# A change to a kernel

A Trainium2 kernel in Tile. Each change is traced through the code before it is run; then its result is given, and at the end why.

## The inputs

From the reference program:

~~~python
D_MODEL = 1024
BATCH = 1
SEQ = 256
DEPTH = 2
GRID_W = 64
CTX_LEN = 256
HEAD_DIM = 64
A_HEADS = 8
A_KV_HEADS = 2
B_HEADS = 8
NB_KH_MAX = 8
NB_KW = 16
C_HEADS = 16
C_KV_HEADS = 2
C_WINDOW = 128
Q_BLOCK = 128
D_FF = 2816
CONV_W = 3
ROPE_THETA = 10000.0
LN_EPS = 1e-5
RMS_EPS = 1e-6
NEG = -1e30
DN_ALPHA = (2 * DEPTH) ** 0.25
DN_BETA = (8 * DEPTH) ** -0.25
N_EVEN = (DEPTH + 1) // 2
N_ODD = DEPTH // 2
A_Q = A_HEADS * HEAD_DIM
A_KV = A_KV_HEADS * HEAD_DIM
B_W = B_HEADS * HEAD_DIM
EVEN_IN = A_Q + 2 * A_KV + 3 * B_W
EVEN_MIX = A_Q + B_W
C_Q = C_HEADS * HEAD_DIM
C_KV = C_KV_HEADS * HEAD_DIM
ODD_IN = C_Q + 2 * C_KV
ODD_MIX = C_Q
CHUNK = 64
EPS = 1e-6
MLA_HEADS = 6
MLA_Q_RANK = 256
MLA_KV_RANK = 128
MLA_NOPE = 64
MLA_ROPE = 32
MLA_V = 64
DIFF_HEADS = 6
DIFF_QK = 32
DIFF_V = 2 * DIFF_QK
CH_HEADS = 4
CH_HD = 64
CH_LEFT = 8
CH_BAND = (CH_LEFT + 1) * CHUNK
REL_MAX = 256
N_REL = REL_MAX + CHUNK
MLA_WIDTH = MLA_HEADS * MLA_V
DIFF_WIDTH = DIFF_HEADS * DIFF_V
def setup_inputs(seed=0):
    out = dict(first_inputs(seed))
    for name, value in second_inputs(seed + 1).items():
        if name != "x":
            out[name + "_2"] = value
    return out
def setup_inputs(seed=0):
    import zlib
    import numpy as np
    out = dict(_drawn_inputs(seed))
    spreads = {}
    factors = {'ev_q_gain': 8.0,
     'ev_k_gain': 8.0,
     'ev_rpb': 8.0,
     'od_sink': 8.0,
     'ffn_conv_b': 6.391,
     'attn_norm_2': 4.201,
     'mla_q_norm_2': 8.0,
     'mla_kv_norm_2': 6.359,
     'diff_norm_2': 32.078,
     'mla_out_norm_2': 23.999,
     'chunk_out_norm_2': 26.579,
     'ffn_norm_2': 7.429,
     'ffn_conv_b_2': 6.984,
     'final_norm_2': 26.992}
    for name, (base, spread) in spreads.items():
        noise = np.random.default_rng([zlib.crc32(name.encode()), seed]).standard_normal(out[name].shape)
        drawn = base * np.exp(spread * noise) if base else spread * noise
        out[name] = __import__('jax').numpy.asarray(drawn.astype(out[name].dtype))
    for name, factor in factors.items():
        out[name] = (out[name] * factor).astype(out[name].dtype)
    return out
~~~

## The kernel

This version passes the check below. Parts that the changes do not touch are left out, as marked.

~~~python
import math
from contextlib import ExitStack
import numpy as np
import concourse.bass as bass
import concourse.tile as tile
from concourse import mybir
from concourse._compat import with_exitstack
F32 = mybir.dt.float32
F32R = mybir.dt.float32r
I32 = mybir.dt.int32
AF = mybir.ActivationFunctionType
ALU = mybir.AluOpType
AX = mybir.AxisListType
P = 128
DM = 1024
KC = 8
DFF = 2816
NFF = 22
ALPHA = 4.0 ** 0.25
# ... lines 20 to 23 left out
    half = 32
# ... lines 25 to 32 left out
    first = np.zeros((128, 416), np.float32)
# ... lines 34 to 53 left out
def kernel_body(ctx: ExitStack, tc: tile.TileContext, I, out, dbg=None):
    nc = tc.nc
    dbg = dbg or {}
    const = ctx.enter_context(tc.tile_pool(name="const", bufs=1))
    stream = ctx.enter_context(tc.tile_pool(name="stream", bufs=1))
    stat = ctx.enter_context(tc.tile_pool(name="stat", bufs=1))
    uid = [0]
    def nm(s):
        uid[0] += 1
        return f"{s}{uid[0]}"
    nwork = {}
    work_pool = [None, None]
    def work_phase(**bufs):
        if work_pool[0] is not None:
            work_pool[0].close()
        nwork.clear()
        nwork.update(bufs)
        work_pool[0] = ExitStack()
        work_pool[1] = work_pool[0].enter_context(tc.tile_pool(name=nm("work"), bufs=1, reuse_waits="tile"))
    def wtile(tag, shape, dt):
        return work_pool[1].tile([P] + list(shape), dt, tag=tag, bufs=nwork[tag], name=nm(tag))
    nbank = {}
    bank_pool = [None, None]
    def psum_phase(**bufs):
# ... lines 78 to 82 left out
        bank_pool[1] = bank_pool[0].enter_context(tc.tile_pool(
            name=nm("psum"), bufs=1, space=bass.MemoryType.PSUM, reuse_waits="tile"))
    ctx.callback(lambda: [p[0].close() for p in (work_pool, bank_pool) if p[0]])
    def bt(shape, dt=F32):
        return wtile("b", shape, dt)
    def mt(shape, dt=F32):
        return wtile("m", shape, dt)
    def sm(shape, dt=F32):
        return wtile("s", shape, dt)
    def at(shape, dt=F32R):
        return stream.tile([P] + list(shape), dt, tag="a", bufs=8, name=nm("a"))
    def xt():
        return stream.tile([P, DM], F32, tag="x", bufs=4, name=nm("x"))
    def st(n):
        return stat.tile([P, n], F32, tag="st", bufs=36, name=nm("st"))
    def pt(tag="t"):
        tag = "acc" if tag == "s" and nbank.get("s") == 0 else tag
        return bank_pool[1].tile([P, 512], F32, tag=tag, bufs=nbank[tag], name=nm("ps_" + tag))
    def attention_banks():
        psum_phase(acc=4, s=0, t=3, o=1)
    def ffn_banks():
        psum_phase(acc=4, t=4)
# ... lines 105 to 111 stand in the diff
        return ct(shape, dt, name, const1)
    DVE, ACT = mybir.EngineType.DVE, mybir.EngineType.Activation
    def ordered(*engines):
        return tc.manual_schedule(engines=set(engines))
    turn = [0]
    def ev(o, i, act=1, dve=1):
        turn[0] += 1
        if turn[0] % (act + dve) < act:
            nc.scalar.copy(o, i)
        else:
            nc.vector.tensor_copy(o, i)
    def TT(o, a, b, op, e=None):
        (e or nc.vector).tensor_tensor(o, a, b, op=op)
    def STT(o, a, s, b, op0, op1):
        nc.vector.scalar_tensor_tensor(o, a, s, b, op0=op0, op1=op1)
    def f(x):
        return x.bitcast(F32)
    def wraw(src, r0, nr, c0, w):
# ... lines 130 to 141 stand in the diff
            self.T, self.npk = T, 512 // T
            self.tiles = [at([self.npk, 2, T]) for _ in range((nkc + self.npk - 1) // self.npk)]
        def hi(self, kc, sl=slice(None)):
            return self.tiles[kc // self.npk][:, kc % self.npk, 0, sl]
        def lo(self, kc, sl=slice(None)):
            return self.tiles[kc // self.npk][:, kc % self.npk, 1, sl]
    def tok(t):
        return slice(t * P, (t + 1) * P)
    def prod_tok(act, nkc, src, c0, w, toks, use):
        per = max(1, min(nkc, 1024 // w))
        while nkc % per:
            per -= 1
        toks = list(toks)
        wts = {}
        for t0 in range(0, len(toks), 2):
            tt = toks[t0:t0 + 2]
            ps = {t: pt("acc") for t in tt}
            for k0 in range(0, nkc, per):
                if t0 == 0:
                    wts[k0] = wload(src, k0 * P, per, c0, w)
                hi, lo = wts[k0]
                prod_part(act, nkc, ps, k0, per, hi, lo, w)
            for t in tt:
                use(t, ps[t])
# ... lines 166 to 183 left out
    perm64 = kfirst[:, 256:384]
    selcol = kfirst[:, 384:416]
    def rsqrt(o, v):
        n = v.shape[-1]
        nc.gpsimd.tensor_tensor(o, v, nhalf if n == 1 else nhalf.to_broadcast([P, n]), op=ALU.pow)
    def tr(o, i, n=P):
        nc.tensor.transpose(o, i, ident[:n, :n])
# ... lines 191 to 196 left out
        src = I["x"] if t < 2 else I["ctx"]
        nc.gpsimd.dma_start(x, src[0, (t % 2) * P:(t % 2 + 1) * P, :])
        xin.append(x)
    cTw = c1([KC, 64], F32, "cTw")
# ... lines 201 to 217 left out
        p_ = pt()
# ... lines 219 to 222 left out
    adab = c1([96], F32, "adab")
    cols(adab, [r128(I["ada_b"], "l (k p) -> (l k) p")], 96)
    lncol = c1([64], F32, "lncol")
# ... lines 226 to 228 left out
    gates = c1([DM], F32, "gates")
    nc.gpsimd.memset(gates, 0.0)
    for l in range(2):
        for gi, kind in enumerate((2, 5)):
            r = 2 * (2 * l + gi)
            nc.gpsimd.dma_start(
                gates[r:r + 2, :], I["ada_b"][l:l + 1, kind * DM:(kind + 1) * DM].to_broadcast([2, DM]))
# ... lines 236 to 269 stand in the diff
        nc.vector.tensor_copy(sel, selcol[:, r:r + 1].to_broadcast([P, P]))
        g = bt([DM])
        for half in range(2):
            p_ = pt()
            nc.tensor.matmul(p_, sel, gates[:, half * 512:half * 512 + 512], start=True, stop=True)
            ev(g[:, half * 512:half * 512 + 512], p_)
        return g
    GB = c1([3, 2, 8, 2], F32, "GB")
    def make_gb(idx, lnrow, l, ks, kb):
        g_, b_ = lngc[:, lnrow, :], lnbc[:, lnrow, :]
        gb = g_.unsqueeze(2).to_broadcast([P, 8, 2])
        bb = b_.unsqueeze(2).to_broadcast([P, 8, 2])
        s1, sh = mcol[:, l, ks], mcol[:, l, kb]
        TT(GB[:, idx, 0], s1, gb, ALU.mult)
        TT(GB[:, idx, 1], s1, bb, ALU.mult)
        TT(GB[:, idx, 1], GB[:, idx, 1], sh, ALU.add)
    def to_actT(dst, pairs, affine, t0=0):
        def split(k2, tf):
            sl = slice(t0, t0 + 256)
            if dst.npk == 2:
                nc.scalar.copy(dst.tiles[k2][:, :, 0, :], tf)
                TT(dst.tiles[k2][:, :, 1, :], tf, f(dst.tiles[k2][:, :, 0, :]), ALU.subtract)
            else:
                for kk in range(2):
                    kc = 2 * k2 + kk
                    nc.scalar.copy(dst.hi(kc, sl), tf[:, kk])
                    TT(dst.lo(kc, sl), tf[:, kk], f(dst.hi(kc, sl)), ALU.subtract)
        last = None
        with ordered(DVE, ACT):
            for k2 in range(4):
                p_ = pt()
                pv = p_.rearrange("p (k t) -> p k t", k=2)
                for kk in range(2):
                    for i, x in enumerate(pairs):
                        kc = 2 * k2 + kk
                        tr(pv[:, kk, i * P:(i + 1) * P], x[:, kc * P:(kc + 1) * P])
                tf = sm([2, 256])
                for kk in range(2):
                    m, a = affine(2 * k2 + kk)
                    if kk == 0:
                        if a is None:
                            nc.scalar.mul(tf[:, kk], pv[:, kk], m)
                        else:
                            nc.scalar.activation(tf[:, kk], pv[:, kk], AF.Identity, bias=a, scale=m)
                    else:
                        if a is None:
                            nc.vector.tensor_scalar(tf[:, kk], pv[:, kk], m, None, op0=ALU.mult)
                        else:
                            nc.vector.tensor_scalar(tf[:, kk], pv[:, kk], m, a, op0=ALU.mult, op1=ALU.add)
                if last:
# ... lines 320 to 328 stand in the diff
                ada_chunk(*fillers.pop(0))
    xT = ActT(8, 512)
    for w in range(2):
        to_actT(xT, xin[2 * w:2 * w + 2],
                lambda kc, w=w: (mcol[:, 0, 1, kc, w:w + 1], mcol[:, 0, 0, kc, w:w + 1]), t0=256 * w)
    maskB = c1([256], F32, "maskB")
    nc.gpsimd.dma_start(maskB, I["k_once"][:, 0:256])
    maskW = c1([2, 256], F32R, "maskW")
    cm = ct([384], F32R, "cm")
    for dst, o, w in ((maskW.rearrange("p b k -> p (b k)"), 256, 512), (cm, 768, 384)):
        r_ = sm([w])
        nc.gpsimd.dma_start(r_, I["k_once"][:, o:o + w])
# ... lines 341 to 346 stand in the diff
        nc.scalar.mul(hi, src, scale)
        STT(lo, src, scale, f(hi), ALU.mult, ALU.subtract)
    def k_split(nh, src, scale):
        d, lo = sm([nh, 128], F32R), sm([nh * 64], F32R)
        nc.scalar.mul(d.rearrange("p h (a d) -> p h a d", a=2), src.unsqueeze(2).to_broadcast([P, nh, 2, 64]), scale)
        STT(lo.rearrange("p (h d) -> p h d", d=64), src, scale, f(d[:, :, 0:64]), ALU.mult, ALU.subtract)
        return d, lo
    def k_transposed(src, nh, kk_dst, klo_dst, scale=1.0):
        d, lo = k_split(nh, src, scale)
        p_ = pt()
        for i in range(nh):
            tr(p_[:, i * P:(i + 1) * P], f(d[:, i, :]))
        pv = p_.rearrange("p (h q) -> p h q", q=P)
        for dst, a, b in kk_dst:
            ev(dst, pv[:, a:b, :])
        p_ = pt()
        for i in range(nh // 2):
            tr(p_[:, i * P:(i + 1) * P], f(lo[:, i * P:(i + 1) * P]))
        ev(klo_dst, p_[:, 0:nh // 2 * P].rearrange("p (h q) -> p h q", q=P))
    def transposes(pd, nk, heads_n):
# ... lines 367 to 369 left out
        for h0 in range(0, heads_n, per):
            hs = list(range(h0, min(heads_n, h0 + per)))
# ... lines 372 to 382 left out
    def pv_pair(ops, col, pts, vs):
        nkb = pts[0].shape[1]
        for kb in range(nkb):
            for s in range(2):
                nc.tensor.matmul(ops[64 * s:64 * s + 64, col:col + P], vs(s, kb), pts[s][:, kb, :],
                                 start=(kb == 0), stop=(kb == nkb - 1))
    def o_to_tok(ops, npair, rs, dst):
        w = npair * P
        u = sm([512])
        ev(u[:, :w], ops[:, :w])
        p_ = pt()
        for i in range(npair):
# ... lines 395 to 416 stand in the diff
        sv = src.rearrange("p h (a b i) -> p h a b i", a=2, b=2)
        tv = tmp.rearrange("p h (a b i) -> p h a b i", a=2, b=2)
        sn = sinT[:, t, :].rearrange("p (a b i) -> p a b i", a=2, b=2)
        for b in range(2):
            TT(tv[:, :, :, b, :], sv[:, :, :, 1 - b, :],
               sn[:, :, b, :].unsqueeze(1).to_broadcast([P, nh, 2, 16]), ALU.mult, nc.gpsimd if b else nc.vector)
        TT(dst, src, c, ALU.mult)
        TT(dst, dst, tmp, ALU.add)
    W = I["ev_w_in"][0]
    vA = sm([4, 128])
# ... lines 427 to 472 stand in the diff
        rsum = st(2 * n)
# ... lines 474 to 491 stand in the diff
            for i in range(nh):
                j = (i % 2) * per + i // 2
                o = 2 * i0 + i
                nc.scalar.activation(pd[:, i, :], view(i), AF.Exp, bias=nmx[:, j:j + 1], accum_out=rsum[:, o:o + 1])
            pts = transposes(pd, nk, nh)
            for ip in range(per):
                pv_pair(ops, (i0 + ip) * P, pts[2 * ip:2 * ip + 2],
# ... lines 499 to 571 stand in the diff
        return g
    def ln_token(halves, xres, gate):
        tt = bt([DM])
        stats = stat.tile([P, 2, 6], F32, tag="bn", bufs=4, name=nm("bn"))
        for hh in range(2):
            sl = slice(hh * 512, hh * 512 + 512)
            TT(tt[:, sl], halves[hh], gate[:, sl], ALU.mult)
            STT(tt[:, sl], xres[:, sl], ALPHA, tt[:, sl], ALU.mult, ALU.add)
            nc.vector.bn_stats(stats[:, hh, :], tt[:, sl])
        mv = st(2)
        nc.vector.bn_aggr(mv, stats)
        ve = st(1)
        nc.vector.tensor_scalar(ve, mv[:, 1:2], 1e-5, None, op0=ALU.add)
        rs = st(1)
        rsqrt(rs, ve)
        nmr = st(1)
# ... lines 588 to 595 stand in the diff
        return r
    taps = ct([4, 176], F32, "taps")
    for li, (cw, cb, l) in enumerate((("ffn_conv_w", "ffn_conv_b", 0), ("ffn_conv_w", "ffn_conv_b", 1),
                                      ("ffn_conv_w_2", "ffn_conv_b_2", 0), ("ffn_conv_w_2", "ffn_conv_b_2", 1))):
        wr = r128(I[cw][l], "j (k p) -> (j k) p")
        cols(taps[:, li, 0:128], [wr[0:128, :]], 128)
        cols(taps[:, li, 128:176], [wr[128:132, :], r128(I[cb][l:l + 1], "o (k p) -> (o k) p")], 48)
    def ffn_up(li, T, act, wup, s, causal):
        nseg = T // 256
        npk = 512 // T
        tp = taps[:, li]
        accs = {}
        for nme, base in (("a", 0), ("g", DFF)):
# ... lines 609 to 614 left out
            acc = [sm([512]) for _ in range(2)] if T == 512 else [sm([512])]
            accs[nme] = acc
            for fb in range(2):
                for sg in range(nseg):
                    sl = slice(sg * 256, sg * 256 + 256)
                    for kc in range(8):
                        hi, lo = wt[kc // 4]
                        wh, wl = hi[:, kc % 4, fb * P:(fb + 1) * P], lo[:, kc % 4, fb * P:(fb + 1) * P]
# ... lines 623 to 648 left out
    def ffn(li, T, act, wup, wdn, causal, before_last=None, last=None):
# ... lines 650 to 676 left out
        hs = {}
# ... lines 678 to 696 left out
        def down_last(use):
            f0, f1 = parts[-1]
            wts = {(hf, f2): wload(wdn, f2 * P, 2, hf * 512, 512) for hf in range(2) for f2 in range(f0, f1, 2)}
            for pair in ((2, 3), (0, 1)):
                acc = {(t, hf): pt("acc") for t in pair for hf in range(2)}
                for (t, hf), o in acc.items():
                    for ff in range(f0, f1):
                        hi, lo = wts[hf, f0 + (ff - f0) // 2 * 2]
                        k, h = (ff - f0) % 2, hs[ff]
                        nc.tensor.matmul(o, h(0, t), hi[:, k, :], start=(ff == f0), stop=False)
                        nc.tensor.matmul(o, h(0, t), lo[:, k, :], start=False, stop=False)
                        nc.tensor.matmul(o, h(1, t), hi[:, k, :], start=False, stop=(ff == f1 - 1))
                use(pair, acc)
        for ip, (f0, f1) in enumerate(parts):
            for s in range(f0 // 2, f1 // 2):
                hs[2 * s], hs[2 * s + 1] = ffn_up(li, T, act, wup, s, causal)
            if ip == len(parts) - 1:
                down_last(lambda pair, acc: last(ysb, pair, acc))
                break
            down_part(ip)
            for f0_ in range(f0, f1):
                hs.pop(f0_)
# ... lines 719 to 737 stand in the diff
        nc.vector.bn_aggr(mv, bn)
        ve = st(1)
        nc.vector.tensor_scalar(ve, mv[:, 1:2], 1e-5, None, op0=ALU.add)
        rs = st(1)
        rsqrt(rs, ve)
        nmr = st(1)
# ... lines 744 to 766 stand in the diff
    x2 = []
    bns = [stat.tile([P, 2, 6], F32, tag="bn", bufs=4, name=nm("bn")) for _ in range(4)]
    def residual(ysb):
        for t in (2, 3, 0, 1):
            nc.gpsimd.tensor_tensor(ysb[t], ysb[t], g5[t // 2], op=ALU.mult)
            STT(ysb[t], x1[t], ALPHA, ysb[t], ALU.mult, ALU.add)
    def norm_pair(ysb, pair, acc):
        w = pair[0] // 2
        with ordered(DVE):
            for t in pair:
                for hf in range(2):
                    sl = slice(hf * 512, hf * 512 + 512)
# ... lines 779 to 783 left out
        to_actT(xT, [ysb[t] for t in pair],
                lambda kc: (GB[:, 1, 0, kc, w:w + 1], GB[:, 1, 1, kc, w:w + 1]), t0=256 * w)
        if w == 0:
            lg, lb = bcrow(I["ln_g"][0, 1:2, :]), bcrow(I["ln_b"][0, 1:2, :])
# ... lines 788 to 793 left out
    work_phase(wr=4, wh=5, wl=5, b=12, s=9)
# ... lines 795 to 797 left out
    W = I["od_w_in"][0]
    vv = sm([4, 128])
    kk1 = bt([2, 512], F32R)
    klo1 = sm([512], F32R)
    def use_kv(t, p_):
        e1 = sm([2, 64])
        nc.scalar.copy(e1, p_[:, 0:128].rearrange("p (h d) -> p h d", d=64))
        ev(vv[:, t, :], p_[:, 128:256])
        if t < 2:
            r = sm([2, 64])
            rope(r, e1, 2, t, sm)
            e1 = r
        k_transposed(e1, 2, [(kk1[:, :, tok(t)], 0, 2)], klo1[:, tok(t)].unsqueeze(1))
# ... lines 811 to 817 stand in the diff
        qg.append(qs)
        def use(t, p_):
            e1 = sm([8, 64])
            nc.scalar.copy(e1, p_.rearrange("p (h d) -> p h d", d=64))
            r = sm([8, 64])
            rope(r, e1, 8, t, sm)
            sq_ = bt([8, 128], F32R)
            stack_split(sq_, r, 8, 0.125, g == 0)
            for h0 in (0, 4):
                p2 = pt()
                for i in range(4):
                    tr(p2[:, i * P:(i + 1) * P], f(sq_[:, h0 + i, :]))
# ... lines 830 to 833 left out
    for g in range(2):
        qs = qg[g]
        hs = 64 * g
        for qb in range(2):
            ops = pt("o")
            rsum = st(8)
            for ip in range(4):
                pd = bt([2, 512])
# ... lines 842 to 851 left out
                TT(mx, mx, sk, ALU.max)
                nc.vector.tensor_scalar(nmx, mx, -1.0, None, op0=ALU.mult)
                for s in range(2):
                    nc.scalar.activation(pd[:, s, :], views[s], AF.Exp, bias=nmx[:, s:s + 1],
                                         accum_out=rsum[:, 2 * ip + s:2 * ip + s + 1])
                es = st(2)
                TT(es, sk, nmx, ALU.add)
                nc.scalar.activation(es, es, AF.Exp)
                TT(rsum[:, 2 * ip:2 * ip + 2], rsum[:, 2 * ip:2 * ip + 2], es, ALU.add)
                pts = transposes(pd, 512, 2)
# ... lines 862 to 876 stand in the diff
    for t in range(2):
        ln_finish(tts[t], bns[t])
        x1.append(ln_res(tts[t], lg, lb))
    to_actT(xT, tts, lambda kc: (GB[:, 2, 0, kc, 0:1], GB[:, 2, 1, kc, 0:1]))
    b2 = cl([54], F32, "b2")
# ... lines 882 to 902 left out
    c1 = 6.28125
# ... lines 904 to 937 left out
    for l in range(2):
        STT(nlam[:, l:l + 1], le[:, 2 * l + 1:2 * l + 2], -LI[l], le[:, 2 * l:2 * l + 1], ALU.add, ALU.subtract)
    GB2 = cl([2, 8], F32, "GB2")
    TT(GB2[:, 0], lngc[:, 3, :], b2[:, 0:8], ALU.mult)
    TT(GB2[:, 1], lnbc[:, 3, :], b2[:, 0:8], ALU.mult)
    ffn_banks()
    acc = ffn(1, 256, xT, I["ffn_w_up"][1], I["ffn_w_down"][1], False)
    g5 = bcast_gate(1, 1, 0)
    lg, lb = bcrow(I["ln_g"][1, 1:2, :]), bcrow(I["ln_b"][1, 1:2, :])
    x, xhat = [], []
    with ordered(DVE):
        for t in range(2):
# ... lines 950 to 956 stand in the diff
    to_actT(xT, xhat, lambda kc: (GB2[:, 0, kc:kc + 1], GB2[:, 1, kc:kc + 1]))
    for t in range(2):
        x.append(ln_res(xhat[t], lg, lb, nc.vector if t else nc.gpsimd))
    attention_banks()
    if "x3" in dbg:
        for t in range(2):
            nc.sync.dma_start(dbg["x3"][t], x[t])
    work_pool[0].close()
    work_pool[0] = None
    first.close()
    work_phase(wr=4, wh=5, wl=5, b=13, m=5, s=6)
    def rms_stat(src_list, width):
        n = len(src_list)
        ss = st(n)
# ... lines 971 to 973 left out
        v_ = st(n)
        nc.vector.tensor_scalar(v_, ss, 1.0 / width, 1e-6, op0=ALU.mult, op1=ALU.add)
        rs = st(n)
        rsqrt(rs, v_)
        return rs
    def rms_tok(x_):
        rs = rms_stat([x_], DM)
        o = bt([DM])
        nc.vector.tensor_scalar(o, x_, rs, None, op0=ALU.mult)
# ... lines 983 to 985 left out
    for l in range(2):
        W = I["w_in_2"][l]
# ... lines 988 to 1041 left out
            def hi(self, kc, sl=slice(None)):
                return cqT.hi(2, sl)
            def lo(self, kc, sl=slice(None)):
                return cqT.lo(2, sl)
# ... lines 1046 to 1048 left out
        for half in range(2):
# ... lines 1050 to 1053 left out
        for half in range(2):
# ... lines 1055 to 1069 left out
        for srcs, dst in ((qf, qm), (kf, km)):
# ... lines 1071 to 1081 left out
        for which, dst in ((0, qd), (1, kd)):
# ... lines 1083 to 1121 left out
        ytok = [xt() for _ in range(2)]
# ... lines 1123 to 1222 left out
        for qb in range(2):
            attend_mc(qb, "m", 3, 1)
        project_c()
        for qb in range(2):
            attend_diff(qb)
        for qb in range(2):
# ... lines 1229 to 1232 left out
        yT = ActT(8, 256)
# ... lines 1234 to 1243 left out
        for hf in range(2):
# ... lines 1245 to 1247 left out
        xT = ActT(8, 256)
# ... lines 1249 to 1251 left out
        acc = ffn(2 + l, 256, xT, I["w_ffn_in_2"][l], I["w_ffn_out_2"][l], True)
# ... lines 1253 to 1263 left out
        rs = rms_stat([x[t]], DM)
# ... lines 1265 to 1280 left out
def build(nc, arrays, dbg=None):
    I = {n: nc.dram_tensor(f"in_{n}", a.shape, mybir.dt.from_np(a.dtype), kind="ExternalInput").ap()
# ... lines 1283 to 1295 left out
~~~

## The check

Each version is built for the chip and then run in the instruction-level simulator with its race detector on. The run must end, and the outputs must be finite and agree with the reference within bounds. A version can fail by a data race, a semaphore race, a deadlock, NaN or inf, wrong values, a read of memory that it has not written, or a refusal by the build. The simulator fills memory that was never written with NaN and refuses most reads of bytes that still belong to an earlier tile. Tile gives a tile its slot at its first write; tiles of one tag take their slots in the order in which the code first writes them, while other ready work may be reordered; a deadlock over slots is found when the kernel is built.

## Change 1, to the kernel above

~~~diff
--- before.py
+++ after.py
@@ -105,7 +105,7 @@
     first = ExitStack()
     const1 = first.enter_context(tc.tile_pool(name="const1", bufs=1))
     attention_banks()
-    work_phase(wr=3, wh=4, wl=4, b=15, m=6, s=8)
+    work_phase(wr=2, wa=2, wh=4, wl=4, b=5, kb=6, vb=2, pd=2, bb=1, bh=2, xr=2, s=7)
     def ct(shape, dt=F32, name="c", pool=None):
         return (pool or const).tile([P] + list(shape), dt, name=name, tag=name)
     def c1(shape, dt=F32, name="c"):
@@ -130,12 +130,14 @@
         raw = wtile("wr", [nr, w], F32)
         nc.sync.dma_start(raw, src[r0:r0 + P * nr, c0:c0 + w].rearrange("(k p) f -> p k f", p=P))
         return raw
+    nload = [0]
     def wload(src, r0, nr, c0, w):
         raw = wraw(src, r0, nr, c0, w)
         hi = wtile("wh", [nr, w], F32R)
         lo = wtile("wl", [nr, w], F32R)
         nc.scalar.copy(hi, raw)
-        TT(lo, raw, f(hi), ALU.subtract)
+        nload[0] += 1
+        TT(lo, raw, f(hi), ALU.subtract, nc.gpsimd if nload[0] % 4 == 0 else None)
         return hi, lo
     class ActT:
         def __init__(self, nkc, T):
@@ -236,34 +238,37 @@
     mcol = c1([2, 4, 8, 2], F32, "mcol")
     KIND = {0: 0, 1: 1, 3: 2, 4: 3}
     def ada_chunk(l, n):
-        kind, half = n // 2, n % 2
+        kind, quarter = n // 4, n % 4
         gi = 2 * l + (0 if kind == 2 else 1) if kind in (2, 5) else 0
         sh = 32 - 2 * gi
+        raws = []
+        for q in range(2):
+            raw = wtile("wa" if "wa" in nwork else "wr", [4, 256], F32)
+            nc.sync.dma_start(raw, I["ada_w"][l, q * 512:q * 512 + 512, n * 256:n * 256 + 256]
+                              .rearrange("(k p) f -> p k f", p=P))
+            raws.append(raw)
         p_ = pt("acc")
-        for q in range(4):
-            raw = wraw(I["ada_w"][l], q * 256, 2, n * 512, 512)
-            for kk in range(2):
-                kc = 2 * q + kk
-                j = kc % 4
-                nc.tensor.matmul(p_[32 * j:32 * j + 32, :], cTw[:, kc, sh:sh + 32], raw[:, kk, :],
-                                 start=(kc < 4), stop=(kc >= 4))
+        for q in range(2):
+            for j in range(4):
+                nc.tensor.matmul(p_[32 * j:32 * j + 32, 0:256], cTw[:, 4 * q + j, sh:sh + 32], raws[q][:, j, :],
+                                 start=(q == 0), stop=(q == 1))
         if kind in (2, 5):
-            g = gates[:, half * 512:half * 512 + 512]
-            TT(g, p_, g, ALU.add)
+            g = gates[:, quarter * 256:quarter * 256 + 256]
+            TT(g, p_[:, 0:256], g, ALU.add)
             return
-        a = sm([512])
-        nc.scalar.copy(a, p_)
+        a = sm([256])
+        nc.scalar.copy(a, p_[:, 0:256])
         p2 = pt()
-        for i in range(4):
+        for i in range(2):
             tr(p2[:, i * P:(i + 1) * P], a[:, i * P:(i + 1) * P])
-        red = st(8)
+        red = st(4)
         nc.vector.tensor_reduce(
             red.rearrange("p (f c) -> p f c", c=2),
-            p2.rearrange("p (f j c) -> p f c j", f=4, j=4)[:, :, 0:2, :], axis=AX.X, op=ALU.add)
-        b0 = 48 * l + kind * 8 + half * 4
-        STT(mcol[:, l, KIND[kind], half * 4:half * 4 + 4, :], red.rearrange("p (f c) -> p f c", c=2),
+            p2[:, 0:256].rearrange("p (f j c) -> p f c j", f=2, j=4)[:, :, 0:2, :], axis=AX.X, op=ALU.add)
+        b0 = 48 * l + kind * 8 + quarter * 2
+        STT(mcol[:, l, KIND[kind], quarter * 2:quarter * 2 + 2, :], red.rearrange("p (f c) -> p f c", c=2),
             1.0 if kind in (1, 4) else 0.0,
-            adab[:, b0:b0 + 4].unsqueeze(2).to_broadcast([P, 4, 2]), ALU.add, ALU.add)
+            adab[:, b0:b0 + 2].unsqueeze(2).to_broadcast([P, 2, 2]), ALU.add, ALU.add)
     def bcast_gate(l, gi, who):
         r = 2 * (2 * l + gi) + who
         sel = sm([P])
@@ -320,9 +325,10 @@
                     split(*last)
                 last = (k2, tf)
             split(*last)
-    for n in range(4):
-        ada_chunk(0, n)
-    fillers = [(0, n) for n in (4, 5, 6, 7, 8, 9, 10, 11)] + [(1, n) for n in range(12)]
+    for quarter in range(4):
+        for kind in range(2):
+            ada_chunk(0, 4 * kind + quarter)
+    fillers = [(0, n) for n in range(8, 24)] + [(1, n) for n in range(24)]
     def filler(n=1):
         for _ in range(n):
             if fillers:
@@ -341,6 +347,8 @@
         nc.scalar.copy(dst, r_)
     ident_r = ct([P], F32R, "ident_r")
     nc.scalar.copy(ident_r, ident)
+    perm64_r = c1([P], F32R, "perm64_r")
+    nc.scalar.copy(perm64_r, perm64)
     def stack_split(stage, src, nh, scale, hi_first):
         o = 0 if hi_first else 64
         hi, lo = stage[:, :, o:o + 64], stage[:, :, 64 - o:128 - o]
@@ -395,22 +403,30 @@
             tr(p_[:, i * P:(i + 1) * P], u[:, i * P:(i + 1) * P])
         TT(dst.rearrange("p (h d) -> p h d", d=64), p_[:, :w].rearrange("p (h d) -> p h d", d=64),
            rs.unsqueeze(2).to_broadcast([P, 2 * npair, 64]), ALU.mult)
-    def o_to_actT(dst, srcs, T):
-        for t, src in enumerate(srcs):
-            for k4 in range(2):
-                p_ = pt()
-                for i in range(4):
-                    tr(p_[:, i * P:(i + 1) * P], src[:, (k4 * 4 + i) * P:(k4 * 4 + i + 1) * P])
-                for i in range(4):
-                    kc = k4 * 4 + i
-                    v = p_[:, i * P:(i + 1) * P]
-                    nc.scalar.copy(dst.hi(kc, tok(t)), v)
-                    TT(dst.lo(kc, tok(t)), v, f(dst.hi(kc, tok(t))), ALU.subtract)
-    g10 = mt([10, 64])
-    nc.gpsimd.dma_start(g10[:, 0, :], I["ev_q_gain"].to_broadcast([P, 64]))
-    nc.gpsimd.dma_start(g10[:, 8, :], I["ev_k_gain"].to_broadcast([P, 64]))
-    nc.gpsimd.tensor_copy(g10[:, 1:8, :], g10[:, 0:1, :].to_broadcast([P, 7, 64]))
-    nc.gpsimd.tensor_copy(g10[:, 9, :], g10[:, 8, :])
+    class HeadsT:
+        def __init__(self, nt, halves):
+            self.tiles = {(t, hf): new() for t in range(nt) for hf, new in enumerate(halves)}
+        def half(self, t, hf):
+            return self.tiles[t, hf].rearrange("p (k a t) -> p k a t", k=4, a=2)
+        def hi(self, kc, sl):
+            return self.half(sl.start // P, kc // 4)[:, kc % 4, 0, :]
+        def lo(self, kc, sl):
+            return self.half(sl.start // P, kc // 4)[:, kc % 4, 1, :]
+    def o_norm(ops, npair, rs, dst):
+        w = npair * P
+        r = sm([w])
+        nc.vector.tensor_copy(r.rearrange("p (h d) -> p h d", d=64), rs.unsqueeze(2).to_broadcast([P, 2 * npair, 64]))
+        p_ = pt()
+        for i in range(npair):
+            tr(p_[:, i * P:(i + 1) * P], r[:, i * P:(i + 1) * P])
+        u, v = sm([w]), sm([npair, P])
+        nc.scalar.copy(u, p_[:, :w])
+        TT(v, ops[:, :w].rearrange("p (k t) -> p k t", t=P), u.rearrange("p (k t) -> p k t", t=P), ALU.mult)
+        nc.scalar.copy(dst[:, :, 0, :], v)
+        TT(dst[:, :, 1, :], v, f(dst[:, :, 0, :]), ALU.subtract)
+    gain = c1([2, 64], F32, "gain")
+    nc.gpsimd.dma_start(gain[:, 0, :], I["ev_q_gain"].to_broadcast([P, 64]))
+    nc.gpsimd.dma_start(gain[:, 1, :], I["ev_k_gain"].to_broadcast([P, 64]))
     def rope(dst, src, nh, t, alloc):
         c = cosT[:, t, :].unsqueeze(1).to_broadcast([P, nh, 64])
         tmp = alloc([nh, 64])
@@ -427,46 +443,54 @@
     qA = {(w, g): bt([4, 256], F32R) for w in (1, 0) for g in range(2)}
     kkA = bt([2, 512], F32R)
     kloA = sm([512], F32R)
-    e1s = {}
+    def norm_rope(t, h0, nh, p_):
+        e1 = sm([nh, 64])
+        ev(e1, p_[:, 0:nh * 64].rearrange("p (h d) -> p h d", d=64))
+        sq = sm([nh, 64])
+        nc.scalar.square(sq, e1)
+        ss = st(nh)
+        nc.vector.tensor_reduce(ss, sq, axis=AX.X, op=ALU.add)
+        v_ = st(nh)
+        nc.vector.tensor_scalar(v_, ss, 1.0 / 64, 1e-6, op0=ALU.mult, op1=ALU.add)
+        rs = st(nh)
+        rsqrt(rs, v_)
+        for k, a, b in ((0, 0, min(nh, 8 - h0)), (1, 8 - h0, nh)):
+            if a < b:
+                nc.gpsimd.tensor_tensor(e1[:, a:b], e1[:, a:b], gain[:, k:k + 1].to_broadcast([P, b - a, 64]), op=ALU.mult)
+        TT(e1, e1, rs.unsqueeze(2).to_broadcast([P, nh, 64]), ALU.mult)
+        if t < 2:
+            qn = sm([nh, 64])
+            rope(qn, e1, nh, t, sm)
+            return qn
+        return e1
+    def q_stage(t, qn, heads_):
+        n = len(heads_)
+        sq_ = wtile("pd", [n, 128], F32R)
+        for i0, i1, first in ((0, sum(h < 4 for h, _ in heads_), True), (sum(h < 4 for h, _ in heads_), n, False)):
+            if i0 == i1:
+                continue
+            stack_split(sq_[:, i0:i1], qn[:, i0:i1], i1 - i0, 0.125, first)
+            p_ = pt()
+            for i in range(i0, i1):
+                tr(p_[:, (i - i0) * P:(i - i0 + 1) * P], f(sq_[:, i, :]))
+            a = heads_[i0][0] % 4
+            ev(qA[t // 2, 0 if first else 1][:, a:a + i1 - i0, tok(t % 2)],
+               p_[:, 0:(i1 - i0) * P].rearrange("p (h q) -> p h q", q=P))
     def use_a0(t, p_):
-        e1s[t] = mt([10, 64])
-        ev(e1s[t][:, 0:6, :], p_[:, 0:384].rearrange("p (h d) -> p h d", d=64))
+        qn = norm_rope(t, 0, 6, p_)
+        q_stage(t, qn, [(h, h) for h in range(6)])
     def use_a1(t, p_):
-        ev(e1s[t][:, 6:10, :], p_[:, 0:256].rearrange("p (h d) -> p h d", d=64))
         ev(vA[:, t, :], p_[:, 256:384])
-        stage_a(t, e1s.pop(t))
-    def stage_a(t, e1):
-        sq = mt([10, 64])
-        nc.scalar.square(sq, e1)
-        ss = st(10)
-        nc.vector.tensor_reduce(ss, sq, axis=AX.X, op=ALU.add)
-        v_ = st(10)
-        nc.vector.tensor_scalar(v_, ss, 1.0 / 64, 1e-6, op0=ALU.mult, op1=ALU.add)
-        rs = st(10)
-        rsqrt(rs, v_)
-        nc.gpsimd.tensor_tensor(e1, e1, g10, op=ALU.mult)
-        TT(e1, e1, rs.unsqueeze(2).to_broadcast([P, 10, 64]), ALU.mult)
-        qn = e1
-        if t < 2:
-            qn = mt([10, 64])
-            rope(qn, e1, 10, t, mt)
-        sq_ = bt([8, 128], F32R)
-        stack_split(sq_[:, 0:4], qn[:, 0:4], 4, 0.125, True)
-        stack_split(sq_[:, 4:8], qn[:, 4:8], 4, 0.125, False)
-        for h0 in (0, 4):
-            p_ = pt()
-            for i in range(4):
-                tr(p_[:, i * P:(i + 1) * P], f(sq_[:, h0 + i, :]))
-            ev(qA[t // 2, h0 // 4][:, :, tok(t % 2)], p_.rearrange("p (h q) -> p h q", h=4))
-        k_transposed(qn[:, 8:10], 2, [(kkA[:, :, tok(t)], 0, 2)], kloA[:, tok(t)].unsqueeze(1))
+        qn = norm_rope(t, 6, 4, p_)
+        q_stage(t, qn, [(6, 0), (7, 1)])
+        k_transposed(qn[:, 2:4], 2, [(kkA[:, :, tok(t)], 0, 2)], kloA[:, tok(t)].unsqueeze(1))
     prod_tok(xT, 8, W, 0, 384, (2, 3, 0, 1), use_a0)
     filler()
     prod_tok(xT, 8, W, 384, 384, (2, 3, 0, 1), use_a1)
     filler()
-    ytok = [xt() for _ in range(4)]
-    def attn_l0(qb, pairs, q_of, kk_of, klo_of, v_of, dst, bias=None):
-        lat = qb < 2
-        nk, k0 = (512, 0) if lat else (256, 256)
+    yT = HeadsT(4, [lambda: stream.tile([P, DM], F32R, tag="x", bufs=4, name=nm("y")), lambda: at([DM])])
+    def attn_l0(qb, pairs, score, v_of, dst):
+        nk, k0 = (512, 0) if qb < 2 else (256, 256)
         per = 512 // nk
         n = len(pairs)
         ops = pt("o")
@@ -474,18 +498,12 @@
         for i0 in range(0, n, per):
             hs_ = [h for pr in pairs[i0:i0 + per] for h in pr]
             nh = len(hs_)
-            pd = bt([nh, nk])
+            pd = wtile("pd", [nh, nk], F32)
             nmx = st(nh)
             banks = [pt("s"), pt("s")]
             view = lambda i: banks[i % 2][:, (i // 2) * nk:(i // 2) * nk + nk]
             for i, h in enumerate(hs_):
-                q, hs = q_of(h)
-                v = view(i)
-                nc.tensor.matmul(v, q, kk_of(h)[:, k0:k0 + nk], start=True, stop=False)
-                nc.tensor.matmul(v, q[hs:hs + 64], klo_of(h)[hs:hs + 64, k0:k0 + nk],
-                                 start=False, stop=(bias is None or not lat))
-                if bias is not None and lat:
-                    nc.tensor.matmul(v[:, 0:256], perm64, bias(h), start=False, stop=True)
+                score(h, view(i), slice(k0, k0 + nk))
             for i in range(2):
                 nc.vector.tensor_reduce(nmx[:, i * per:(i + 1) * per], banks[i].rearrange("p (h k) -> p h k", h=per),
                                         axis=AX.X, op=ALU.max, negate=True)
@@ -499,73 +517,73 @@
                         lambda s, kb: v_of(hs_[2 * ip + s], k0 // P + kb))
         rs = st(2 * n)
         nc.vector.reciprocal(rs, rsum)
-        o_to_tok(ops, n, rs, dst)
+        o_norm(ops, n, rs, dst)
     def project_b(g):
-        qs, ks = {w: bt([4, 256], F32R) for w in (1, 0)}, [bt([2, 512], F32R) for _ in range(2)]
-        kl = bt([2, 512], F32R)
-        v = bt([4, 256])
-        def use_q(t, p_):
-            src = p_[:, 0:256].rearrange("p (h d) -> p h d", d=64)
-            stg = sm([4, 128], F32R)
-            sv = stg.rearrange("p (a b) x -> p a b x", b=2)
-            s4 = src.rearrange("p (a b) d -> p a b d", b=2)
-            stack_split(sv[:, :, 0], s4[:, :, 0], 2, 0.125, True)
-            stack_split(sv[:, :, 1], s4[:, :, 1], 2, 0.125, False)
-            p2 = pt()
-            for i in range(4):
-                tr(p2[:, i * P:(i + 1) * P], f(stg[:, i, :]))
-            ev(qs[t // 2][:, :, tok(t % 2)], p2.rearrange("p (h q) -> p h q", h=4))
-        def use_k(t, p_):
-            k_transposed(p_[:, 0:256].rearrange("p (h d) -> p h d", d=64), 4,
-                         [(ks[i][:, :, tok(t)], 2 * i, 2 * i + 2) for i in range(2)], kl[:, :, tok(t)])
-        def use_v(t, p_):
-            ev(v[:, t, :], p_[:, 0:256])
-        for kind, use in ((0, use_q), (1, use_k), (2, use_v)):
-            prod_tok(xT, 8, W, 768 + 512 * kind + 256 * g, 256, (2, 3, 0, 1), use)
-            filler()
-        return qs, ks, kl, v
-    def attend_b(g, qs, ks, kl, v, fill):
-        for qb in (2, 3, 0, 1):
-            bb = None
-            if qb < 2:
-                bb = bt([4, 256])
-                for ql in range(2):
-                    for h in range(4):
-                        qr = 2 * qb + ql
-                        base = I["ev_rpb"][0, 4 * g + h]
-                        src = bass.AP(base.tensor, base.offset + (7 - qr) * 31 - 48, [[1, 64], [31, 4], [1, 64]])
-                        nc.gpsimd.dma_start(
-                            bb[64 * ql:64 * ql + 64, h, :].rearrange("p (a b) -> p a b", a=4), src)
-                nc.gpsimd.tensor_tensor(bb, bb, maskB.unsqueeze(1).to_broadcast([P, 4, 256]), op=ALU.add)
-            attn_l0(qb, [(0, 1), (2, 3)],
-                    lambda h: (qs[qb // 2][:, h, tok(qb % 2)], 64 * (h % 2)),
-                    lambda h: ks[h // 2][:, h % 2, :],
-                    lambda h: kl[:, h // 2, :],
-                    lambda h, kb: v[:, kb, h * 64:h * 64 + 64],
-                    ytok[qb][:, 512 + 256 * g:768 + 256 * g],
-                    bias=(lambda h: bb[:, h, :]) if bb is not None else None)
-            filler(fill)
+        qk = []
+        for kind in range(2):
+            wts = [wload(W, k * 512, 4, 768 + 512 * kind + 256 * g, 256) for k in range(2)]
+            for pr in range(2):
+                p_ = pt("acc")
+                for kc in range(8):
+                    hi, lo = (w[:, kc % 4, pr * P:(pr + 1) * P] for w in wts[kc // 4])
+                    nc.tensor.matmul(p_, hi, xT.hi(kc), start=(kc == 0), stop=False)
+                    nc.tensor.matmul(p_, hi, xT.lo(kc), start=False, stop=False)
+                    nc.tensor.matmul(p_, lo, xT.hi(kc), start=False, stop=(kc == 7))
+                d = wtile("kb", [2, 512], F32R)
+                sc = 1.0 if kind else 0.125
+                nc.scalar.mul(d[:, 0, :], p_, sc)
+                STT(d[:, 1, :], p_, sc, f(d[:, 0, :]), ALU.mult, ALU.subtract)
+                qk.append(d)
+        v = wtile("vb", [4, 256], F32)
+        prod_tok(xT, 8, W, 1792 + 256 * g, 256, (2, 3, 0, 1), lambda t, p_: ev(v[:, t, :], p_[:, 0:256]))
+        return qk[0:2], qk[2:4], v
+    def load_bias(g, qb, pr):
+        bb = wtile("bb", [2, 256], F32)
+        for ql in range(2):
+            for h in range(2):
+                base = I["ev_rpb"][0, 4 * g + 2 * pr + h]
+                src = bass.AP(base.tensor, base.offset + (7 - 2 * qb - ql) * 31 - 48, [[1, 64], [31, 4], [1, 64]])
+                nc.gpsimd.dma_start(bb[64 * ql:64 * ql + 64, h, :].rearrange("p (a b) -> p a b", a=4), src)
+        nc.gpsimd.tensor_tensor(bb, bb, maskB.unsqueeze(1).to_broadcast([P, 2, 256]), op=ALU.add)
+        d = wtile("bh", [2, 2, 256], F32R)
+        nc.scalar.copy(d[:, 0], bb)
+        nc.gpsimd.tensor_tensor(d[:, 1], bb, f(d[:, 0]), op=ALU.subtract)
+        return d
+    def attend_a(qb):
+        def score(h, o, ks):
+            q, hs, k = qA[qb // 2, h // 4][:, h % 4, tok(qb % 2)], 64 * (h // 4), h // 4
+            nc.tensor.matmul(o, q, kkA[:, k, ks], start=True, stop=False)
+            nc.tensor.matmul(o, q[hs:hs + 64], kloA[hs:hs + 64, ks], start=False, stop=True)
+        attn_l0(qb, [(0, 1), (2, 3), (4, 5), (6, 7)], score,
+                lambda h, kb: vA[:, kb, (h // 4) * 64:(h // 4) * 64 + 64], yT.half(qb, 0))
+    def attend_b(qb, g, qs, ks_, v):
+        bias = {pr: load_bias(g, qb, pr) for pr in range(2)} if qb < 2 else None
+        def score(h, o, ks):
+            pr, hs = h // 2, 64 * (h % 2)
+            q, k = qs[pr][hs:hs + 64, :, tok(qb)], ks_[pr][hs:hs + 64, :, ks]
+            nc.tensor.matmul(o, q[:, 0, :], k[:, 0, :], start=True, stop=False)
+            nc.tensor.matmul(o, q[:, 0, :], k[:, 1, :], start=False, stop=False)
+            nc.tensor.matmul(o, q[:, 1, :], k[:, 0, :], start=False, stop=bias is None)
+            if bias:
+                nc.tensor.matmul(o[:, 0:256], perm64_r, bias[pr][:, 0, h % 2, :], start=False, stop=False)
+                nc.tensor.matmul(o[:, 0:256], perm64_r, bias[pr][:, 1, h % 2, :], start=False, stop=True)
+        attn_l0(qb, [(0, 1), (2, 3)], score, lambda h, kb: v[:, kb, h * 64:h * 64 + 64],
+                yT.half(qb, 1)[:, 2 * g:2 * g + 2])
     b0 = project_b(0)
-    for qb in (2, 3, 0, 1):
-        attn_l0(qb, [(0, 1), (2, 3), (4, 5), (6, 7)],
-                lambda h: (qA[qb // 2, h // 4][:, h % 4, tok(qb % 2)], 64 * (h // 4)),
-                lambda h: kkA[:, h // 4, :],
-                lambda h: kloA,
-                lambda h, kb: vA[:, kb, (h // 4) * 64:(h // 4) * 64 + 64],
-                ytok[qb][:, 0:512])
-        filler(1)
-    attend_b(0, *b0, 1)
+    filler(4)
+    for qb in (2, 3):
+        attend_a(qb)
     b1 = project_b(1)
-    attend_b(1, *b1, 1)
-    filler(99)
+    filler(8)
+    for qb in (0, 1):
+        attend_a(qb)
+    for g, b in ((0, b0), (1, b1)):
+        for qb in (2, 3):
+            attend_b(qb, g, *b)
+    for g, b in ((0, b0), (1, b1)):
+        for qb in (0, 1):
+            attend_b(qb, g, *b)
     make_gb(0, 0, 0, 3, 2)
-    make_gb(1, 1, 1, 1, 0)
-    make_gb(2, 2, 1, 3, 2)
-    if "ytok" in dbg:
-        for t in range(4):
-            nc.sync.dma_start(dbg["ytok"][t], ytok[t])
-    yT = ActT(8, 512)
-    o_to_actT(yT, ytok, 512)
     def bcrow(a):
         g = bt([DM])
         nc.gpsimd.dma_start(g, a.to_broadcast([P, DM]))
@@ -588,8 +606,8 @@
         STT(nmr, mv[:, 0:1], -1.0, rs, ALU.mult, ALU.mult)
         nc.scalar.activation(tt, tt, AF.Identity, bias=nmr, scale=rs)
         return tt
-    def ln_res(xh, lg, lb, e=None):
-        r = xt()
+    def ln_res(xh, lg, lb, e=None, o=None):
+        r = xt() if o is None else o
         e = e or nc.gpsimd
         e.tensor_tensor(r, xh, lg, op=ALU.mult)
         e.tensor_tensor(r, r, lb, op=ALU.add)
@@ -719,19 +737,18 @@
             if ip == len(parts) - 2:
                 before_last(ysb)
     g2 = [bcast_gate(0, 0, w) for w in range(2)]
-    xres = []
-    for t in range(4):
-        x = bt([DM])
+    def x_half(t, hf):
+        x = wtile("xr", [512], F32)
         src = I["x"] if t < 2 else I["ctx"]
-        nc.gpsimd.dma_start(x, src[0, (t % 2) * P:(t % 2 + 1) * P, :])
-        xres.append(x)
+        nc.gpsimd.dma_start(x, src[0, (t % 2) * P:(t % 2 + 1) * P, hf * 512:hf * 512 + 512])
+        return x
     Wo = I["ev_w_out"][0]
-    tts = [bt([DM]) for _ in range(4)]
+    tts = [xt() for _ in range(4)]
     bns = [stat.tile([P, 2, 6], F32, tag="bn", bufs=4, name=nm("bn")) for _ in range(4)]
     def ln_half(tt, bn, src, hf, gate, x):
         sl = slice(hf * 512, hf * 512 + 512)
         TT(tt[:, sl], src, gate[:, sl], ALU.mult)
-        STT(tt[:, sl], x[:, sl], ALPHA, tt[:, sl], ALU.mult, ALU.add)
+        STT(tt[:, sl], x, ALPHA, tt[:, sl], ALU.mult, ALU.add)
         nc.vector.bn_stats(bn[:, hf, :], tt[:, sl])
     def ln_finish(tt, bn):
         mv = st(2)
@@ -744,23 +761,28 @@
         STT(nmr, mv[:, 0:1], -1.0, rs, ALU.mult, ALU.mult)
         nc.scalar.activation(tt[:, 0:512], tt[:, 0:512], AF.Identity, bias=nmr, scale=rs)
         nc.vector.tensor_scalar(tt[:, 512:1024], tt[:, 512:1024], rs, nmr, op0=ALU.mult, op1=ALU.add)
-    for hf in range(2):
-        prod_tok(yT, 8, Wo, hf * 512, 512, range(4),
-                 lambda t, p_: ln_half(tts[t], bns[t], p_, hf, g2[t // 2], xres[t]))
+    xT = ActT(8, 512)
+    x1 = {}
+    for w in (1, 0):
+        pair = (2 * w, 2 * w + 1)
+        for hf in range(2):
+            prod_tok(yT, 8, Wo, hf * 512, 512, pair,
+                     lambda t, p_: ln_half(tts[t], bns[t], p_, hf, g2[t // 2], x_half(t, hf)))
+        for t in pair:
+            ln_finish(tts[t], bns[t])
+        to_actT(xT, [tts[t] for t in pair],
+                lambda kc: (GB[:, 0, 0, kc, w:w + 1], GB[:, 0, 1, kc, w:w + 1]), t0=256 * w)
+    filler(99)
+    make_gb(1, 1, 1, 1, 0)
+    make_gb(2, 2, 1, 3, 2)
+    ffn_banks()
+    work_phase(wr=4, wh=5, wl=5, b=15, s=8)
     lg, lb = bcrow(I["ln_g"][0, 0:1, :]), bcrow(I["ln_b"][0, 0:1, :])
-    xT = ActT(8, 512)
-    x1 = []
-    for w in range(2):
-        for t in (2 * w, 2 * w + 1):
-            ln_finish(tts[t], bns[t])
-            x1.append(ln_res(tts[t], lg, lb))
-        to_actT(xT, tts[2 * w:2 * w + 2],
-                lambda kc, w=w: (GB[:, 0, 0, kc, w:w + 1], GB[:, 0, 1, kc, w:w + 1]), t0=256 * w)
+    for t in (2, 3, 0, 1):
+        x1[t] = ln_res(tts[t], lg, lb, o=tts[t])
     if "x1" in dbg:
         for t in range(4):
             nc.sync.dma_start(dbg["x1"][t], x1[t])
-    ffn_banks()
-    work_phase(wr=4, wh=5, wl=5, b=15, s=8)
     g5 = [bcast_gate(0, 1, w) for w in range(2)]
     x2in = xT
     xT = ActT(8, 512)
@@ -811,7 +833,7 @@
     prod_tok(xT, 8, W, 1024, 256, (2, 3, 0, 1), use_kv)
     sinkb = c1([16], F32, "sinkb")
     nc.gpsimd.dma_start(sinkb, I["od_sink"].to_broadcast([P, 16]))
-    ytok = [bt([DM]) for _ in range(2)]
+    yT = HeadsT(2, [lambda: at([DM])] * 2)
     qg = []
     def project_q(g):
         qs = [bt([4, 256], F32R) for _ in range(2)]
@@ -862,15 +884,13 @@
                 pv_pair(ops, ip * P, pts, lambda s, kb: vv[:, kb, g * 64:g * 64 + 64])
             rs = st(8)
             nc.vector.reciprocal(rs, rsum)
-            o_to_tok(ops, 4, rs, ytok[qb][:, g * 512:g * 512 + 512])
-    yT = ActT(8, 256)
-    o_to_actT(yT, ytok, 256)
+            o_norm(ops, 4, rs, yT.half(qb, g))
     g2 = bcast_gate(1, 0, 0)
     tts = [bt([DM]) for _ in range(2)]
     bns = [stat.tile([P, 2, 6], F32, tag="bn", bufs=4, name=nm("bn")) for _ in range(2)]
     for hf in range(2):
         prod_tok(yT, 8, I["od_w_out"][0], hf * 512, 512, range(2),
-                 lambda t, p_: ln_half(tts[t], bns[t], p_, hf, g2, x2[t]))
+                 lambda t, p_: ln_half(tts[t], bns[t], p_, hf, g2, x2[t][:, hf * 512:hf * 512 + 512]))
     lg, lb = bcrow(I["ln_g"][1, 0:1, :]), bcrow(I["ln_b"][1, 0:1, :])
     xT = ActT(8, 256)
     x1 = []
@@ -950,7 +970,7 @@
             tt = bt([DM])
             bn = stat.tile([P, 2, 6], F32, tag="bn", bufs=4, name=nm("bn"))
             for hf in range(2):
-                ln_half(tt, bn, acc[t, hf], hf, g5, x1[t])
+                ln_half(tt, bn, acc[t, hf], hf, g5, x1[t][:, hf * 512:hf * 512 + 512])
             ln_finish(tt, bn)
             xhat.append(tt)
     xT = ActT(8, 256)
~~~

### Trace

1. Hunks in order. (a) The first `work_phase` drops `m`, cuts `wr` to 2, `b` to 5 and `s` to 7, and adds tags `wa=2, kb=6, vb=2, pd=2, bb=1, bh=2, xr=2`. (b) `wload` sends every fourth low-part subtract to GpSimd. (c) `ada_chunk` handles 256 columns, with two `wa` tiles and half a PSUM bank. (d) The preamble runs eight quarter chunks; `fillers` has 16 + 24 = 40 entries. (e) `perm64_r` is added. (f) `o_to_actT` and `g10` go; `HeadsT`, `o_norm` and `gain` come. (g) The A projection becomes `norm_rope` and `q_stage`. (h) `yT` takes 4 `x` and 4 `a` tiles. (i) `attn_l0` takes a `score` function. (j) `project_b` writes transposed q and k into `kb`; `load_bias` uses `bb` and `bh`; the attend order changes. (k) `ln_res` gains `o`. (l) `x_half` uses `xr`, `tts` uses `x`, and the output projection runs per pair. (m) The odd layer uses `HeadsT` and `o_norm`.

2. Space of the first phase. Old: wr 12, wh 16, wl 16, b 60, m 15, s 16, which is 135 KiB. New: wr 8, wa 8, wh 16, wl 16, b 20, kb 24, vb 8, pd 8, bb 2, bh 8, xr 4, s 14, which is 136 KiB. `gain` and `perm64_r` add 1 KiB and `g10` was inside `m`. Growth is about 2 KiB; the whole total cannot be formed because the constants are partly left out. This stays a small open risk.

3. `wload` on GpSimd. `raw`, `hi` and `lo` are all SBUF, and the Trainium skill's PSUM page only forbids GpSimd a PSUM operand. The subtract in `load_bias` and the gain multiply on `e1` are SBUF too. Legal.

4. `ada_chunk`, does the reduction still cover all K? q=0 starts strips j=0..3 and q=1 adds chunks 4..7, with strip j at partitions 32j, columns 0:256. The strips sit in different quadrants, so one strip's start does not clear another's bits. The row `q * 512 + k * 128` matches `cTw[:, 4 * q + j]`. After the transpose of two 128-blocks, `p2[:, 0:256]` splits as f=2, j=4, c=32, and `red` is 4 wide. The `b0` step of 2 per quarter gives 8 per kind. Consistent.

5. Filler order. Preamble chunks 0..7 give kinds 0 and 1. Fillers before `make_gb(0, 0, 0, 3, 2)`: 1 + 1 + 4 + 8 = 14, so n = 8..21 of layer 0. Kinds 3 and 4 need n = 12..19: done. `g2` needs kind 2, n = 8..11: done. Kind 5 needs n = 20..23, and `filler(99)` stands before `g5`. `make_gb(1, 1, 1, 1, 0)` follows `filler(99)`. No missing value.

6. `s` slots in the A projection. `vA` and `kloA` hold two of seven. For t=0 the writes are e1, sq, tmp, qn, then d and lo in `k_transposed`: d takes the fifth, lo waits for sq, which frees after the reduce. No cycle there.

7. `b` tag: qA 4 tiles plus `kkA` makes 5 of 5. The next users are the two gate rows of `g2`, which wait for the A attention to finish. That attention does not need `g2`, so they are served later.

8. `project_b` shapes. Each `hi` slice is 128 by 128, the moving operand `xT.hi(kc)` is 128 by 512, and the output fills one bank. q and k land with two heads on the partitions, 64 each, so `qs[pr][hs:hs + 64, ...]` in `score` has K=64. `d[:, 1, :]` is the scaled low part. The arithmetic is sound.

9. `kb` count. One call of `project_b` appends `d = wtile("kb", [2, 512], F32R)` for kind 0 pr 0, kind 0 pr 1, kind 1 pr 0, kind 1 pr 1: four tiles. Two calls give eight, against `kb=6`. Are two of the first four free before the second call finishes?

10. Lifetimes of the first four. Their readers are `attend_b(qb, 0, *b0)` for qb 2, 3, 0, 1. Each `qs[pr]` spans 512 tokens and is sliced `tok(qb)`, so each is read up to qb=1. Each `ks_[pr]` is read with `slice(0, 512)` at qb 0 and 1. So none of the four is released before `attend_b(1, 0, *b0)`, at least for its pair pr.

11. Who needs the seventh and eighth? Slots by hand: q0, q1, k0, k1 of g=0 take 1 to 4; q0, q1 of g=1 take 5 and 6; k0 of g=1, first written by `nc.scalar.mul(d[:, 0, :], p_, sc)`, has none left. It needs a tile of g=0 to go, which needs `attend_b(1, 0)`.

12. Can `attend_b(1, 0)` overtake by reordering? The loops run g=0 at qb 2, 3; g=1 at qb 2, 3; then g=0 at qb 0, 1. `attend_b(2, 1)` scores with `ks_[pr]` of g=1, the missing tiles. Its score banks are `pt("s")`, which becomes tag "acc" since `s=0`, and its `ops = pt("o")` has one bank. Tiles of one tag are first written in code order, so the "acc" and "o" tiles of `attend_b(0, 0)` must come after those of `attend_b(2, 1)`.

13. The cycle closes: k0 of g=1 waits for a g=0 `kb` slot; that waits for the g=0 qb 0 and 1 scores; those wait for "acc" and "o" tiles behind `attend_b(2, 1)`; that waits for k0 of g=1. Even sooner, the "acc" tile holding k0's product is stuck, and later "acc" users queue behind. No order of ready work breaks this.

14. Remaining places. `vb=2` matches two `v` tiles. `bh=2` matches two pairs per qb. `bb=1` frees after two reads. `perm64_r` is written by ACT before its use and has dtype F32R like `bias`. `x` tag: four y tiles hold all four slots when `tts[2]` is first written, so it waits for the hf=1 matmuls; these need only weights and two more "acc" banks, and that may pass by reordering. In `to_actT` for w=1 the new `xT` needs 8 `a` slots while y tiles of t=0, 1 still hold two, inside `ordered(DVE, ACT)`, and the w=0 weight splits need those engines. How that block bars outside work is not printed, so it is only a second suspicion of the same kind.

15. Weighing. The `kb` shortage is met on every schedule and is found when the kernel is built, before any value is computed. The small space growth is the main rival. The forecast is a slot deadlock at `project_b(1)`.

Verdict before the run: it deadlocks (chance of passing: 4 in 100).

### Result

The version deadlocked.

~~~text
DeadlockException: Deadlock detected!
Tile xr710_3122 (needed by I-3123, InstDMACopy from kernel.py::743) is waiting for a slot of tag 'xr' of pool 'work2' (bufs=2); all of that tag's slots are held by xr694_3038, xr695_3043.
Tile bb561_2552 (needed by I-2553, InstDMACopy from kernel.py::546) is waiting for a slot of tag 'bb' of pool 'work2' (bufs=1); all of that tag's slots are held by bb559_2543.
Tile bh560_2549 (needed by I-2550, InstTensorCopy from kernel.py::549) is waiting for a slot of tag 'bh' of pool 'work2' (bufs=2); all of that tag's slots are held by bh533_2436, bh535_2445.
Tile kb338_1586 (needed by I-1587, InstActivation from kernel.py::534) is waiting for a slot of tag 'kb' of pool 'work2' (bufs=6); all of that tag's slots are held by kb233_1001, kb235_1029, kb243_1069, kb245_1097, kb328_1518, kb330_1546.
Tile wh699_3052 (needed by I-3054, InstTensorCopy from kernel.py::138) is waiting for a slot of tag 'wh' of pool 'work2' (bufs=4); all of that tag's slots are held by wh683_2968, wh686_2986, wh689_3004, wh692_3022.
Tile wr704_3086 (needed by I-3087, InstDMACopy from kernel.py::131) is waiting for a slot of tag 'wr' of pool 'work2' (bufs=2); all of that tag's slots are held by wr698_3050, wr701_3068.
Tile wa779_3456 (needed by I-3457, InstDMACopy from kernel.py::247) is waiting for a slot of tag 'wa' of pool 'work2' (bufs=2); all of that tag's slots are held by wa776_3442, wa777_3444.
If the tiles on a line above must be live at the same time, raise bufs= for their tag or give some of them another tag.
  line 1313, in kernel: build(nc, arrays)
  line 1306, in build: with tile.TileContext(nc, schedule_with_timeline_sim=True) as tc:
~~~

## Trying a fix

Steps 9 to 13 found this fault: kb338 is k0 of g=1, while kb233, kb235, kb243 and kb245 belong to g=0 and kb328 and kb330 to g=1. The patch also mends the `a` shortage suspected in step 14.

~~~diff
--- before.py
+++ after.py
@@ -579,8 +579,5 @@
         attend_a(qb)
     for g, b in ((0, b0), (1, b1)):
-        for qb in (2, 3):
-            attend_b(qb, g, *b)
-    for g, b in ((0, b0), (1, b1)):
-        for qb in (0, 1):
+        for qb in (2, 3, 0, 1):
             attend_b(qb, g, *b)
     make_gb(0, 0, 0, 3, 2)
@@ -771,5 +768,6 @@
         for t in pair:
             ln_finish(tts[t], bns[t])
-        to_actT(xT, [tts[t] for t in pair],
+    for w in (1, 0):
+        to_actT(xT, tts[2 * w:2 * w + 2],
                 lambda kc: (GB[:, 0, 0, kc, w:w + 1], GB[:, 0, 1, kc, w:w + 1]), t0=256 * w)
     filler(99)
~~~

All g=0 scores now precede those of g=1. Meanwhile k0 and k1 products of g=1 hold two of four `acc` banks; the v products and each score pair fit the other two, so `xT` frees its `a` slots. Score qb=1, pair 0 then frees two `kb` slots. Both output projections now release y before the new `xT` is written. No space is added; left-out attention lines, the unformed space total and values hidden so far remain risks. Chance of passing: 62 in 100.

The patched version passed the check.

The run confirms that ordering group 0's B attention first breaks the `kb` cycle, and that space sufficed; the patched version was not run on a chip. "before the new `xT` is written" holds in code order only: by slots alone, `xT`'s first six tiles could be written once the y tiles of t=2 and 3 are released. The `to_actT` edit was not tested alone, and the `kb` cure does not rest on it. Whether it is needed turns on how `ordered(DVE, ACT)` bars outside work, which is not printed.

## Why change 1 failed

The rule comes from the message and the stated check: a tag's live tiles cannot outnumber its slots, and tiles of one tag are first written in code order. Before the change the old q and k tiles came from `b`, with 15 slots, and `attend_b(0, *b0, 1)` stood in full before `project_b(1)`, so group 0's tiles could all be released before group 1's were made.

On a chip. The build stops while the instructions are being ordered, so no program exists and nothing reaches a chip.

The trace in hindsight. Steps 9 to 12 decided it, and the message confirms the count.

Step 13 is false in "later "acc" users queue behind". Two k products hold two of the four `acc` banks, and the v products of group 1 still run through the other two. The four `wh` tiles that the message lists as held belong to the first output-projection loads, which come after the v weights were released. The queue forms later, at the group 1 scores.

Step 7 is false where it lets the two gate rows of `g2` wait for the whole A attention to get their `b` slots. The first two `qA` tiles, those with w=1, are read only at qb 2 and 3, so `attend_a(3)` already frees two `b` slots. Its conclusion, that the gate rows are served, still holds.

Step 2's space doubt is settled: the patched version keeps every `bufs` count and passes. Step 14's `x` suspicion is settled too, because the patched version still writes `tts` into the slots that y held. Its `a` suspicion is not shown to be a fault: the patch moved those `to_actT` calls in the same run, and the deadlock message lists no `a` tile.

To carry over. When a change gives tiles another tag or moves their writers and readers, count every tile made before the first one is last read. If they outnumber the slots, check whether the reader that frees a slot depends on the tile still waiting. Code order alone is not such a dependence, since ready work may be reordered. It becomes one when both readers write tiles of a shared tag, here `acc` and `o`, which are first written in code order.
